# Two-layer gated sequence mixer with a chunked bidirectional delta-rule scan

A Trainium2 kernel in raw Bass, and a series of changes to it. Each change is traced through the code, then its result is given.

The kernel runs as a series of blocks in which each engine has its own stream and, inside a block, dependencies between engines are counted semaphores. Early blocks load `xt`, normalise it and run a gated mixing layer; later blocks project the features of the second layer and store them in DRAM. `scan` then makes `NIT` = 40 trips over two sets `s`: the sync engine loads `feat[s]`, the vector engine forms running sums, the scalar engine forms exponentials and gpsimd builds most of the operands. The tensor engine goes through `STEPS`, writing step number i of set `s` to PSUM bank `4 * s + i % 4`. The scalar and vector engines empty those banks and count on `evA[s]` and `evD[s]`, which the tensor engine waits for before it reuses a bank or reads a result copied out of one.

## The inputs

The reference program's inputs, by name, type and shape:

~~~text
x: float32 [1, 1024, 1024]
c: float32 [1, 1024]
ctx: float32 [1, 256, 1024]
c_ctx: float32 [1024]
mod_w: float32 [2, 1024, 3072]
mod_b: float32 [2, 3072]
norm_pre: float32 [2, 1024]
norm_post: float32 [2, 1024]
f_w_in: float32 [1, 1024, 2048]
f_w_mix: float32 [1, 8, 128, 128]
f_b_mix: float32 [1, 1024]
f_w_out: float32 [1, 1024, 1024]
r_mu: float32 [1, 6, 1024]
r_w_in: float32 [1, 4, 1024, 1024]
r_w0: float32 [1, 2, 1024]
r_w1: float32 [1, 2, 1024, 64]
r_w2: float32 [1, 2, 64, 1024]
r_a0: float32 [1, 2, 1024]
r_a1: float32 [1, 2, 1024, 64]
r_a2: float32 [1, 2, 64, 1024]
r_v0: float32 [0, 1024]
r_v1: float32 [0, 1024, 32]
r_v2: float32 [0, 32, 1024]
r_k_k: float32 [1, 1024]
r_k_a: float32 [1, 1024]
r_r_k: float32 [1, 16, 64]
r_ln_w: float32 [1, 1024]
r_ln_b: float32 [1, 1024]
r_w_out: float32 [1, 1024, 1024]
~~~

## The kernel

This version passes the check below. Parts that the changes do not touch are left out, as marked.

~~~python
from contextlib import ExitStack
import numpy as np
import concourse.bass as bass
from concourse import mybir
F32 = mybir.dt.float32
I32 = mybir.dt.int32
ALU = mybir.AluOpType
ACT = mybir.ActivationFunctionType
P = 128
D = 1024
KT = D // P
CTX = 256
LAT = 1024
T = CTX + LAT
HD = 64
LORA = 64
NDIR = 2
CH = 128
NCH = T // CH
NCC = NCH // 2
FG = P
HALF = LAT // 2
BLK = [(0, 512), (512, 512), (1024, 256)]
RMS_EPS = 1e-6
GN_EPS = 64e-5
DECAY = float(np.exp(-0.5))
SHIFT = DECAY * CH / 2
VEC = {}
# ... lines 29 to 33 left out
NVEC = sum(v[1] for v in VEC.values())
FEATS = ("kd", "b", "negkk", "r", "v", "sw")
NF = len(FEATS)
def lat(a):
    return slice(CTX + a, CTX + LAT)
def build(nc, A):
    es = ExitStack()
    with es:
        def sem(name):
            return es.enter_context(nc.semaphore(name))
        def dram(name, shape):
            return nc.dram_tensor(name, shape, F32, kind="Internal").ap()
# ... lines 46 to 54 left out
        ps = es.enter_context(nc.psum_tensor("ps", [P, 8, 512], F32))
        vec = es.enter_context(nc.sbuf_tensor("vec", [P, NVEC], F32))
        mod = es.enter_context(nc.sbuf_tensor("mod", [P, 2, 24, 2], F32))
        pre_s = es.enter_context(nc.sbuf_tensor("pre_s", [P, 2, KT, 2], F32))
        post_s = es.enter_context(nc.sbuf_tensor("post_s", [P, 2, KT, 2], F32))
        ones = es.enter_context(nc.sbuf_tensor("ones", [P, P], F32))
        hones = es.enter_context(nc.sbuf_tensor("hones", [P, P], F32))
        ident = es.enter_context(nc.sbuf_tensor("ident", [P, P], F32))
        eps = es.enter_context(nc.sbuf_tensor("eps", [P, 4], F32))
        kam = es.enter_context(nc.sbuf_tensor("kam", [P, KT], F32))
        nkk = es.enter_context(nc.sbuf_tensor("nkk", [P, KT], F32))
        const_ready = sem("const_ready")
        def vcol(name, i, n=1):
            return vec[:, bass.ds(VEC[name][0] + i, n)]
        with ExitStack() as ph:
            wm = ph.enter_context(nc.sbuf_tensor("mod_slab", [P, 4, KT, P], F32))
            cond = ph.enter_context(nc.sbuf_tensor("cond", [P, KT, 2], F32))
            sig = ph.enter_context(nc.sbuf_tensor("cond_sig", [P, 2 * KT], F32))
# ... lines 73 to 75 left out
            NS = 48
            with nc.Block() as block:
                @block.sync
                def _(sp):
                    sp.dma_start(vec[:], A["vec"]).then_inc(vec_in, 16)
                    for s in range(4):
                        sp.dma_start(wm[:, s], A["modw"][s]).then_inc(slab_in[s], 16)
                    with sp.Fori(1, NS // 4) as i:
                        for s in range(4):
                            sp.wait_ge(mod_mm, i * 4 + (s - 3))
                            sp.dma_start(wm[:, s], A["modw"][i * 4 + s]).then_inc(slab_in[s], 16)
                @block.gpsimd
                def _(g):
# ... lines 89 to 96 left out
                    g.affine_select(out=ident[:], in_=ident[:], compare_op=ALU.not_equal, fill=1.0, base=0,
                                    pattern=[[-1, P]], channel_multiplier=1).then_inc(cst, 1)
                    g.wait_ge(cst, 8)
                    g.memset(hones[0:HD, 0:HD], 1.0).then_inc(cst, 1)
                    g.wait_ge(cst, 9)
                    g.memset(hones[HD:P, HD:P], 1.0).then_inc(cst, 1)
                @block.scalar
                def _(act):
                    act.wait_ge(vec_in, 16)
                    act.activation(sig[:], vec[:, 0:2 * KT], ACT.Sigmoid).then_inc(cond_sig, 1)
# ... lines 107 to 109 left out
                    def link(ins):
                        n[0] += 1
                        ins.then_inc(vchain, 1)
                        v.wait_ge(vchain, n[0])
# ... lines 114 to 134 left out
                def _(pe):
                    pe.wait_ge(cond_ready, 1)
                    with pe.Fori(0, NS // 4) as i:
                        for s in range(4):
                            pe.wait_ge(slab_in[s], i * 16 + 16)
                            pe.wait_ge(mod_out, i * 4 + (s - 1 if s >= 2 else 0))
                            for k in range(KT):
                                mm = pe.matmul(ps[:, s % 2, 0:2], wm[:, s, k, :], cond[:, k, :], start=k == 0, stop=k == KT - 1)
                            mm.then_inc(mod_mm, 1)
        def rms_stats(ph, tag, src, ntok, loads=None):
            blks = [(a, min(512, ntok - a)) for a in range(0, ntok, 512)]
            sq = ph.enter_context(nc.sbuf_tensor(f"sq_{tag}", [P, 2, ntok], F32))
            rstd = ph.enter_context(nc.sbuf_tensor(f"rstd_{tag}", [P, ntok], F32))
# ... lines 148 to 157 left out
            def tensor(pe):
                for k in range(KT):
# ... lines 160 to 162 left out
                    mm.then_inc(s["sq_used"], 1)
                pe.matmul(ps[:, 7, 0:2], ones[:], ones[:, 0:2], start=True, stop=True).then_inc(s["sum_ready"], 1)
            def vector(v):
                v.wait_ge(s["root"], len(blks))
                v.reciprocal(rstd[:], rstd[:]).then_inc(s["rstd_ready"], 1)
                v.wait_ge(s["rstd_ready"], 1)
            return rstd, s["rstd_ready"], scalar, tensor, vector
        def pre_norm(v, act, layer, src, rstd, rstd_ready, xn, xn_ready, h, h_ready, spill=None):
            if v is not None:
                for k in range(KT):
# ... lines 173 to 180 left out
                                       scale=pre_s[:, layer, k, c:c + 1], bias=mod[:, layer, k, c:c + 1]).then_inc(h_ready, 1)
        l0 = es.enter_context(ExitStack())
        xt = l0.enter_context(nc.sbuf_tensor("xt", [P, KT, T], F32))
        fgo = l0.enter_context(nc.sbuf_tensor("fgo", [P, KT, T], F32))
        h0 = l0.enter_context(nc.sbuf_tensor("h0", [P, KT, T], F32))
        with ExitStack() as ph:
            x_in = [sem(f"x_in{i}") for i in range(2)]
            xn = ph.enter_context(nc.sbuf_tensor("xn0", [P, 2, T], F32))
            xn_ready, h_ready = sem("xn0_ready"), sem("h0_ready")
            rstd, rr, f_act, f_pe, f_dve = rms_stats(ph, "pre0", lambda k: xt[:, k, :], T)
            with nc.Block() as block:
                @block.sync
                def _(sp):
                    for i in range(2):
                        ks = slice(i * KT // 2, (i + 1) * KT // 2)
                        sp.dma_start(xt[:, ks, :], A["xt"][ks].rearrange("k p t -> p k t")).then_inc(x_in[i], 16)
                @block.scalar
                def _(act):
                    f_act(act, lambda e, k: e.wait_ge(x_in[k // (KT // 2)], 16))
                    pre_norm(None, act, 0, None, None, None, xn, xn_ready, h0, h_ready)
                @block.tensor
                def _(pe):
                    f_pe(pe)
                @block.vector
                def _(v):
                    for i in range(2):
                        v.wait_ge(x_in[i], 16)
                    f_dve(v)
                    pre_norm(v, None, 0, lambda k: xt[:, k, :], rstd, rr, xn, xn_ready, h0, h_ready)
        with ExitStack() as ph:
            def sb(name, shape):
                return ph.enter_context(nc.sbuf_tensor(name, shape, F32))
            wi = sb("fw_slab", [P, 2, KT, P])
# ... lines 214 to 230 left out
            with nc.Block() as block:
# ... lines 232 to 246 left out
                def _(pe):
# ... lines 248 to 255 left out
                    with pe.Fori(0, KT) as g:
                        for half, win, done, b0 in ((0, w_in_u, u_mm, 0), (1, w_in_z, z_mm, 3)):
# ... lines 258 to 262 left out
                            for b, (a, n) in enumerate(BLK):
                                for k in range(KT):
                                    mm = pe.matmul(ps[:, b0 + b, 0:n], wi[:, half, k, :], h0[:, k, a:a + n], start=k == 0, stop=k == KT - 1)
                                mm.then_inc(done, 1)
                        pe.wait_ge(u_out, g * 3 + 3)
                        for q in range(NCH // 2):
# ... lines 269 to 286 left out
                def _(act):
                    for g in range(KT):
                        act.wait_ge(cwp, g + 1)
                        act.activation(cw[:, g, :], ps[:, g % 4, 0:2 * P], ACT.Copy).then_inc(cwr, 1)
                    act.wait_ge(cwr, KT)
                    with act.Fori(0, KT) as g:
                        for b, (a, n) in enumerate(BLK):
                            act.wait_ge(u_mm, g * 3 + (b + 1))
                            if b == 0:
                                act.wait_ge(ab_mm, g * 5)
                            act.activation(ub[:, a:a + n], ps[:, b, 0:n], ACT.Copy).then_inc(u_out, 1)
                        for b, (a, n) in enumerate(BLK):
                            act.wait_ge(z_mm, g * 3 + (b + 1))
# ... lines 300 to 302 left out
                        act.wait_ge(f_mm, g * 3 + 2)
                        act.activation(qs[:], ps[:, 4, :], ACT.Copy).then_inc(q_out, 1)
                @block.vector
                def _(v):
                    with v.Fori(0, KT) as g:
# ... lines 308 to 316 left out
                        v.wait_ge(q_out, g + 1)
                        v.tensor_tensor(fb[:, CTX:CTX + HALF], ps[:, 3, :], qs[:], ALU.subtract).then_inc(f_out, 1)
                        v.tensor_tensor(fb[:, CTX + HALF + 1:T][:, ::-1], ps[:, 3, 1:HALF], qs[:, 1:HALF], ALU.add).then_inc(f_out, 1)
                        v.wait_ge(f_out, g * 4 + 4)
                        v.scalar_tensor_tensor(fgo[:, g, :], fb[:], vec[:, bass.ds(g + VEC["f_b_mix"][0], 1)], zb[:, 0, :],
                                               ALU.add, ALU.mult).then_inc(fg_out, 1)
        def out_proj(ph, tag, wts, src, dst, ntok):
            blks = [(a, min(512, ntok - a)) for a in range(0, ntok, 512)]
            nb = len(blks)
            w = ph.enter_context(nc.sbuf_tensor(f"wo_{tag}", [P, 2, KT, P], F32))
            w_in = [sem(f"wo_in{i}_{tag}") for i in range(2)]
            mm_done, out_done = sem(f"o_mm_{tag}"), sem(f"o_out_{tag}")
            with nc.Block() as block:
                @block.sync
                def _(sp):
                    for s in range(2):
                        sp.dma_start(w[:, s], wts[s]).then_inc(w_in[s], 16)
                    with sp.Fori(1, KT // 2) as i:
                        for s in range(2):
                            sp.wait_ge(mm_done, i * (2 * nb) + (s - 1) * nb)
                            sp.dma_start(w[:, s], wts[i * 2 + s]).then_inc(w_in[s], 16)
# ... lines 338 to 351 left out
                def _(act):
                    with act.Fori(0, KT // 2) as i:
                        for s in range(2):
                            for b, (a, n) in enumerate(blks):
                                act.wait_ge(mm_done, i * (2 * nb) + (s * nb + b + 1))
                                act.activation(dst[:, i * 2 + s, a:a + n], ps[:, b, 0:n], ACT.Copy).then_inc(out_done, 1)
        with ExitStack() as ph:
            out_proj(ph, "l0", A["fwout"], fgo, h0, T)
        with ExitStack() as ph:
            rstd, rr, f_act, f_pe, f_dve = rms_stats(ph, "post0", lambda k: h0[:, k, :], T)
            on = ph.enter_context(nc.sbuf_tensor("on0", [P, 2, T], F32))
# ... lines 363 to 365 left out
                def _(act):
                    f_act(act, lambda e, k: None)
                @block.tensor
                def _(pe):
                    f_pe(pe)
                @block.vector
                def _(v):
                    f_dve(v)
                    for k in range(KT):
                        if k >= 2:
                            v.wait_ge(x_ready, 2 * (k - 1))
                        v.tensor_tensor(on[:, k % 2, :], h0[:, k, :], rstd[:], ALU.mult).then_inc(on_ready, 1)
                        v.wait_ge(on_ready, k + 1)
                        for c, seg in ((1, slice(0, CTX)), (0, slice(CTX, T))):
                            v.scalar_tensor_tensor(xt[:, k, seg], on[:, k % 2, seg], post_s[:, 0, k, c:c + 1], xt[:, k, seg],
                                                   ALU.mult, ALU.add).then_inc(x_ready, 1)
        with ExitStack() as ph:
            xn = ph.enter_context(nc.sbuf_tensor("xn1", [P, 2, T], F32))
# ... lines 384 to 387 left out
                def _(sp):
                    sp.dma_start(x1_d, xt[:, :, CTX:T]).then_inc(spill, 16)
                    sp.wait_ge(spill, 16)
                @block.scalar
                def _(act):
                    f_act(act, lambda e, k: None)
                    pre_norm(None, act, 1, None, None, None, xn, xn_ready, h0, h_ready)
                @block.tensor
                def _(pe):
                    f_pe(pe)
                @block.vector
                def _(v):
                    f_dve(v)
                    pre_norm(v, None, 1, lambda k: xt[:, k, :], rstd, rr, xn, xn_ready, h0, h_ready)
        GW = 64
        with ExitStack() as ph:
            nb_ = ph.enter_context(nc.sbuf_tensor("neighbours", [P, 2, T], F32))
# ... lines 405 to 410 left out
                    def link(ins):
                        n[0] += 1
                        ins.then_inc(sc_, 1)
                        v.wait_ge(sc_, n[0])
# ... lines 415 to 447 left out
        hid = lo_.enter_context(nc.sbuf_tensor("lora_hidden", [P, 2, T], F32))
        for m, (mu_i, name) in enumerate(((4, "w"), (5, "a"))):
            with ExitStack() as ph:
                mixed, f_mix = mix(ph, f"lora_{name}", mu_i, 0)
                w1 = ph.enter_context(nc.sbuf_tensor(f"lora_{name}1", [P, KT, P], F32))
# ... lines 453 to 455 left out
                    def _(sp):
                        sp.dma_start(w1[:], A["w1" if m == 0 else "a1"]).then_inc(w_in, 16)
                    @block.vector
                    def _(v):
                        f_mix(v)
                    @block.tensor
                    def _(pe):
                        pe.wait_ge(w_in, 16)
                        for k in range(KT):
                            pe.wait_ge(mixed, k + 1)
                            for b, (a, n) in enumerate(BLK):
                                mm = pe.matmul(ps[:, b, 0:n], w1[:, k, :], xt[:, k, a:a + n], start=k == 0, stop=k == KT - 1)
                        mm.then_inc(mm_done, 1)
                    @block.scalar
                    def _(act):
                        act.wait_ge(mm_done, 1)
                        for b, (a, n) in enumerate(BLK):
                            act.activation(hid[:, m, a:a + n], ps[:, b, 0:n], ACT.Tanh if m == 0 else ACT.Copy).then_inc(out_done, 1)
        with ExitStack() as ph:
            w2 = ph.enter_context(nc.sbuf_tensor("lora_up", [P, 2, P], F32))
            sw = ph.enter_context(nc.sbuf_tensor("sw_out", [P, NDIR, T], F32))
            sa = ph.enter_context(nc.sbuf_tensor("sa_out", [P, NDIR, T], F32))
# ... lines 478 to 536 left out
        with ExitStack() as ph:
            def sb(name, shape):
                return ph.enter_context(nc.sbuf_tensor(name, shape, F32))
# ... lines 540 to 547 left out
            NL = 17
# ... lines 549 to 565 left out
                def _(pe):
                    for k in range(KT):
                        pe.wait_ge(mixed, k + 1)
                    with pe.Fori(0, KT) as j:
                        project(pe, w_in, w, k_mm, k_out, xt, BLK, j)
                        pe.wait_ge(sq_rdy, j + 1)
                        pe.wait_ge(root, j * 3)
                        for b, (a, n) in enumerate(BLK):
                            mm = pe.matmul(ps[:, 3 + b, 0:n], hones[:], sq[:, a:a + n], start=True, stop=True)
                        mm.then_inc(n_mm, 1)
                @block.scalar
                def _(act):
                    with act.Fori(0, KT) as j:
                        for b, (a, n) in enumerate(BLK):
                            act.wait_ge(k_mm, j * 3 + (b + 1))
                            if b == 0:
                                act.wait_ge(chain, j * NL)
                            act.activation(kn[:, a:a + n], ps[:, b, 0:n], ACT.Copy).then_inc(k_out, 1)
                        act.wait_ge(n_mm, j + 1)
                        for b, (a, n) in enumerate(BLK):
                            act.activation(inv[:, a:a + n], ps[:, 3 + b, 0:n], ACT.Sqrt).then_inc(root, 1)
                @block.gpsimd
                def _(g):
                    with g.Fori(0, KT) as j:
                        g.wait_ge(chain, j * NL + 1)
                        g.tensor_tensor(sq[:], kk0[:], kk0[:], ALU.mult).then_inc(sq_rdy, 1)
# ... lines 592 to 596 left out
                        def link(ins, wait=True):
                            n[0] += 1
                            ins.then_inc(chain, 1)
                            if wait:
                                v.wait_ge(chain, j * NL + n[0])
# ... lines 602 to 626 left out
        with ExitStack() as ph:
            def sb(name, shape):
                return ph.enter_context(nc.sbuf_tensor(name, shape, F32))
# ... lines 630 to 635 left out
                def _(sp):
                    with sp.Fori(0, KT) as j:
                        sp.wait_ge(v_mm, j * 3)
                        sp.dma_start(w[:], A["rwin"][j + 2 * KT]).then_inc(w_in, 16)
                        sp.wait_ge(v_out, j * 3 + 3)
                        sp.wait_ge(v_rev, j * 2 + 2)
                        for d in range(NDIR):
                            sp.dma_start(fe_v[j, :, FEATS.index("v"), d], vo[:, d].rearrange("p (c t) -> p c t", t=CH)).then_inc(v_st, 16)
                    sp.wait_ge(v_st, KT * 32)
                @block.tensor
                def _(pe):
                    for k in range(KT):
                        pe.wait_ge(mixed, k + 1)
                    with pe.Fori(0, KT) as j:
                        project(pe, w_in, w, v_mm, v_out, xt, BLK, j)
                @block.scalar
                def _(act):
                    with act.Fori(0, KT) as j:
                        for b, (a, n) in enumerate(BLK):
                            act.wait_ge(v_mm, j * 3 + (b + 1))
                            if b == 0:
                                act.wait_ge(v_st, j * 32)
                            act.activation(vo[:, 0, a:a + n], ps[:, b, 0:n], ACT.Copy).then_inc(v_out, 1)
                @block.vector
                def _(v):
                    f_mix(v)
                    with v.Fori(0, KT) as j:
                        v.wait_ge(v_out, j * 3 + 3)
                        for ins in rev_copy(v, vo[:, 1], vo[:, 0]):
                            ins.then_inc(v_rev, 1)
        LB = [(CTX, 512), (CTX + 512, 512)]
        with ExitStack() as ph:
            def sb(name, shape):
                return ph.enter_context(nc.sbuf_tensor(name, shape, F32))
# ... lines 670 to 676 left out
            with nc.Block() as block:
                @block.sync
                def _(sp):
                    with sp.Fori(0, KT) as j:
# ... lines 681 to 683 left out
                        sp.dma_start(ks[:], ks_d[j]).then_inc(kv_in, 16)
                        sp.dma_start(vn[:].rearrange("p (c t) -> p c t", t=CH), fe_v[j, :, FEATS.index("v"), 0, 2:NCH]).then_inc(kv_in, 16)
                        sp.wait_ge(r_out, j * 2 + 2)
                        sp.wait_ge(r_rev, j * 2 + 2)
                        for d in range(NDIR):
                            sp.dma_start(fe_v[j, :, FEATS.index("r"), d], ro[:, d].rearrange("p (c t) -> p c t", t=CH)).then_inc(r_st, 16)
                        sp.wait_ge(b_out, j + 1)
                        sp.dma_start(bv_d[j], bv[:]).then_inc(b_st, 16)
# ... lines 692 to 705 left out
                def _(act):
                    with act.Fori(0, KT) as j:
                        for b, (a, n) in enumerate(LB):
                            act.wait_ge(r_mm, j * 2 + (b + 1))
                            if b == 0:
                                act.wait_ge(r_st, j * 32)
                                act.wait_ge(rkc, j * 2)
                            act.activation(ro[:, 0, a:a + n], ps[:, b, 0:n], ACT.Copy).then_inc(r_out, 1)
                @block.vector
                def _(v):
# ... lines 716 to 718 left out
                    with v.Fori(0, KT) as j:
# ... lines 720 to 724 left out
                        v.wait_ge(rkc, j * 2 + 1)
                        v.tensor_scalar(rk[:], rk[:], vec[:, bass.ds(j + VEC["r_k"][0], 1)], None, ALU.mult).then_inc(rkc, 1)
                        v.wait_ge(b_mm, j + 1)
                        v.wait_ge(b_st, j * 16)
                        v.tensor_tensor(bv[:].rearrange("p (b t) -> p b t", b=2), ps[:, 3:5, :], vn[:].rearrange("p (b t) -> p b t", b=2),
                                        ALU.mult).then_inc(b_out, 1)
        with ExitStack() as ph:
            def sb(name, shape):
                return ph.enter_context(nc.sbuf_tensor(name, shape, F32))
# ... lines 734 to 739 left out
                def _(sp):
                    with sp.Fori(0, KT) as j:
                        sp.wait_ge(g_mm, j * 2)
                        sp.dma_start(w[:], A["rwin"][j + 3 * KT]).then_inc(w_in, 16)
                        sp.wait_ge(g_out, j * 2 + 2)
                        sp.dma_start(gz_d[j], go[:]).then_inc(g_st, 16)
                    sp.wait_ge(g_st, KT * 16)
                @block.tensor
                def _(pe):
                    for k in range(KT):
                        pe.wait_ge(mixed, k + 1)
                    with pe.Fori(0, KT) as j:
                        project(pe, w_in, w, g_mm, g_out, xt, LB, j)
                @block.scalar
                def _(act):
                    with act.Fori(0, KT) as j:
                        for b in range(2):
                            act.wait_ge(g_mm, j * 2 + (b + 1))
                            act.wait_ge(g_out, j * 2)
                            act.activation(gs[:, b * 512:(b + 1) * 512], ps[:, b, :], ACT.Sigmoid).then_inc(g_sig, 1)
                @block.vector
                def _(v):
                    f_mix(v)
                    with v.Fori(0, KT) as j:
                        for b in range(2):
                            v.wait_ge(g_sig, j * 2 + (b + 1))
                            v.wait_ge(g_st, j * 16)
                            v.tensor_tensor(go[:, b * 512:(b + 1) * 512], gs[:, b * 512:(b + 1) * 512], ps[:, b, :], ALU.mult).then_inc(g_out, 1)
# ... lines 768 to 770 left out
        gl = fin.enter_context(nc.sbuf_tensor("gated", [P, KT, LAT], F32))
        with ExitStack() as ph:
            def sb(name, shape):
                return ph.enter_context(nc.sbuf_tensor(name, shape, F32))
# ... lines 775 to 778 left out
            NL = 9
            b2 = lambda t: t[:].rearrange("p (b t) -> p b t", b=2)
            with nc.Block() as block:
                @block.sync
                def _(sp):
                    with sp.Fori(0, KT) as j:
                        sp.wait_ge(chain, j * NL)
                        for d in range(NDIR):
                            sp.dma_start(yi[:, d].rearrange("p (c t) -> p c t", t=CH), y_v[j, :, d, 2:NCH]).then_inc(y_in, 16)
                        sp.dma_start(bi[:], bv_d[j]).then_inc(bg_in, 16)
                        sp.dma_start(gi[:], gz_d[j]).then_inc(bg_in, 16)
# ... lines 790 to 801 left out
                def _(act):
                    with act.Fori(0, KT) as j:
                        act.wait_ge(chain, j * NL + 2)
                        act.activation(sq[:], yc[:], ACT.Square).then_inc(sqr, 1)
                        act.wait_ge(v_mm, j + 1)
                        act.activation(b2(sd_), ps[:, 2:4, :], ACT.Sqrt, scale=1.0 / HD, bias=eps[:, 1:2]).then_inc(root, 1)
                @block.vector
                def _(v):
                    with v.Fori(0, KT) as j:
                        n = [0]
                        def link(ins):
                            n[0] += 1
                            ins.then_inc(chain, 1)
                            v.wait_ge(chain, j * NL + n[0])
# ... lines 816 to 830 left out
        ol = fin.enter_context(nc.sbuf_tensor("o_last", [P, KT, LAT], F32))
        with ExitStack() as ph:
            out_proj(ph, "l1", A["rwout"], gl, ol, LAT)
        with ExitStack() as ph:
            rstd, rr, f_act, f_pe, f_dve = rms_stats(ph, "post1", lambda k: ol[:, k, :], LAT)
            x1 = ph.enter_context(nc.sbuf_tensor("x1", [P, KT, LAT], F32))
            x_in, on_ready, o_ready, st = sem("x1_in"), sem("on1_ready"), sem("out_ready"), sem("out_stored")
            with nc.Block() as block:
                @block.sync
                def _(sp):
                    sp.dma_start(x1[:], x1_d).then_inc(x_in, 16)
                    for k in range(KT):
                        sp.wait_ge(o_ready, k + 1)
                        sp.dma_start(A["out"][k], x1[:, k, :]).then_inc(st, 16)
                    sp.wait_ge(st, KT * 16)
                @block.scalar
                def _(act):
                    f_act(act, lambda e, k: None)
                @block.tensor
                def _(pe):
                    f_pe(pe)
                @block.vector
                def _(v):
                    f_dve(v)
                    v.wait_ge(x_in, 16)
                    for k in range(KT):
                        v.tensor_tensor(ol[:, k, :], ol[:, k, :], rstd[:], ALU.mult).then_inc(on_ready, 1)
                        v.wait_ge(on_ready, k + 1)
                        v.scalar_tensor_tensor(x1[:, k, :], ol[:, k, :], post_s[:, 1, k, 0:1], x1[:, k, :],
                                               ALU.mult, ALU.add).then_inc(o_ready, 1)
LEVELS = (2, 4, 8, 16, 32, 64)
STEPS = ["at", "a", "akt", "tok1", "tok2", "rbt", "rkt", "t2", "lv"]
for _k in LEVELS:
    STEPS += ([f"t{_k}"] if _k > 2 else []) + ([f"m{_k}"] if _k < 64 else []) + [f"mt{_k}"]
STEPS += ["wt", "sa", "y", "st"]
NSTEP = len(STEPS)
EMPTIED = {n: "D" for n in STEPS}
EMPTIED.update({n: "A" for n in ["at", "tok1", "tok2", "lv", "sa", "y", "mt64"] + [f"m{k}" for k in LEVELS if k < 64]})
A_ORDER = [n for n in STEPS if EMPTIED[n] == "A"]
D_ORDER = [n for n in STEPS if EMPTIED[n] == "D"]
D_ORDER.insert(D_ORDER.index("a") + 1, "mt2_init")
# ... lines 872 to 874 left out
def scan(nc, es, sem, ps, ident, eps, fe_d, y_d):
    NIT = KT * NCC
    U = 4
    ph = es.enter_context(ExitStack())
    def sb(name, shape, dt=F32):
        return ph.enter_context(nc.sbuf_tensor(name, shape, dt))
# ... lines 881 to 890 left out
    TT = {k: big(f"TT{k}_") for k in LEVELS}
    LV, SA = ([sb(f"{n}{s}", [P, U, HD]) for s in two] for n in ("LV", "SA"))
    Y = [sb(f"Y{s}", [P, NDIR, CH]) for s in two]
# ... lines 894 to 897 left out
    ml = {k: sb(f"mask{k}", [P, CH], I32) for k in (1,) + LEVELS}
    mt1 = sb("mask1t", [P, CH], I32)
    tick = sb("tick", [P, 2 * len(D_ORDER)])
    mstrict, mincl = sb("mask_strict", [P, CH], I32), sb("mask_incl", [P, CH], I32)
    ld, cumr, cumxr, expr, xp, rtr, pes, evA, evD, yst = ([sem(f"{n}{s}") for s in two] for n in (
        "feat_in", "cum_ready", "cumx_ready", "exp_ready", "operands_ready", "rt_ready", "step_done", "act_emptied", "dve_emptied", "y_stored"))
    init, msk = sem("scan_init"), sem("mask_ready")
    NA, ND = len(A_ORDER), len(D_ORDER)
    NXP = 9
    def emptied(eng, s, it, name):
        if name in D_ORDER:
            eng.wait_ge(evD[s], it * ND + (D_ORDER.index(name) + 1))
        else:
            eng.wait_ge(evA[s], it * NA + (A_ORDER.index(name) + 1))
    def done(eng, s, it, name):
        eng.wait_ge(pes[s], it * NSTEP + (STEPS.index(name) + 1))
    def bank(s, name):
        return 4 * s + STEPS.index(name) % 4
    def psv(s, name, n=CH):
        return ps[:, bank(s, name), 0:U * n].rearrange("p (u t) -> p u t", u=U)
    bc = lambda m: m[:].unsqueeze(1).broadcast_to([P, U, CH])
    units = [(d, h) for d in range(NDIR) for h in range(2)]
    hp = lambda h: slice(h * HD, (h + 1) * HD)
    with nc.Block() as block:
        @block.gpsimd
        def _(g):
            n = [0]
            def link(ins):
                n[0] += 1
                ins.then_inc(msk, 1)
                g.wait_ge(msk, n[0])
            for k in (1,) + LEVELS:
                m = ml[k]
                link(g.memset(m[:], 1))
                v4 = m[:].rearrange("p (b e c) -> p b e c", e=2, c=k)
                link(g.memset(v4[:, :, 1, :], 0))
                v3 = m[:].rearrange("p (b q) -> p b q", q=2 * k)
                link(g.affine_select(out=v3, in_=v3, compare_op=ALU.is_ge, fill=0, base=-k, pattern=[[-2 * k, CH // (2 * k)], [0, 2 * k]], channel_multiplier=1))
                link(g.affine_select(out=v3, in_=v3, compare_op=ALU.is_ge, fill=0, base=2 * k - 1, pattern=[[2 * k, CH // (2 * k)], [0, 2 * k]], channel_multiplier=-1))
            link(g.memset(mt1[:], 1))
            v3 = mt1[:].rearrange("p (b e) -> p b e", e=2)
            link(g.memset(v3[:, :, 0], 0))
            for m in (1, -1):
                link(g.affine_select(out=v3, in_=v3, compare_op=ALU.is_ge, fill=0, base=0, pattern=[[-2 * m, CH // 2], [0, 2]], channel_multiplier=m))
            for m, base in ((mstrict, -1), (mincl, 0)):
                link(g.memset(m[:], 1))
                link(g.affine_select(out=m[:], in_=m[:], compare_op=ALU.is_ge, fill=0, base=base, pattern=[[1, CH]], channel_multiplier=-1))
            link(g.memset(keep[:], 1.0))
            link(g.memset(keep[:].rearrange("p (j c) -> p j c", c=NCC)[:, :, NCC - 1], 0.0))
            link(g.memset(restart[:], 1.0))
# ... lines 948 to 952 left out
            for s in two:
                link(g.memset(WTz[s][:], 0.0))
                for z in (AKT[s], RBT[s], RKT[s]):
                    link(g.memset(z[:], 0.0))
                for e in [M2[s], MT2[s]] + [TT[k][s] for k in LEVELS]:
                    for u in range(U):
                        g.tensor_copy(e[:, u, :], ident[:]).then_inc(init, 1)
            g.wait_ge(init, 2 * U * 8)
            def operands(n, it):
                for s in two:
                    g.wait_ge(cumr[s], n + 1)
                    if it is not None:
                        g.wait_ge(expr[s], n * 4)
                    g.tensor_tensor(cumx[s][:], cum[s][:], feat[s][:, 5], ALU.subtract).then_inc(cumxr[s], 1)
                for s in two:
                    g.wait_ge(expr[s], n * 4 + 4)
                    if it is not None:
                        done(g, s, it, "rkt")
                    for o, f, e in ((at, 2, 1), (bt, 1, 2), (kt, 0, 2)):
                        g.tensor_tensor(o[s][:], feat[s][:, f], ex[s][:, e], ALU.mult).then_inc(xp[s], 1)
                    g.wait_ge(xp[s], n * NXP + 3)
                    for o, oz in ((at, atz), (bt, btz), (kt, ktz)):
                        for h in two:
                            g.tensor_tensor(oz[s][:, h], o[s][:], hmask[:, h:h + 1].unsqueeze(1).broadcast_to([P, NDIR, CH]),
                                            ALU.mult).then_inc(xp[s], 1)
            operands(0, None)
            with g.Fori(0, NIT) as it:
                operands(it + 1, it)
        @block.sync
        def _(sp):
            for s in two:
                sp.dma_start(feat[s][:], fe_d[s]).then_inc(ld[s], 16)
            def next_load(it, n):
                for s in two:
                    sp.wait_ge(xp[s], it * NXP + NXP)
                    sp.wait_ge(rtr[s], it * 2 + 2)
                    done(sp, s, it, "tok2")
                    sp.dma_start(feat[s][:], fe_d[n * 2 + s]).then_inc(ld[s], 16)
            with sp.Fori(0, NIT - 1) as it:
                next_load(it, it + 1)
            next_load(NIT - 1, 0)
            for s in two:
                sp.wait_ge(ld[s], 16 * (NIT + 1))
        @block.scalar
        def _(act):
            def exps(n, first=False):
                for s in two:
                    act.wait_ge(cumr[s], n + 1)
                    if not first:
                        act.wait_ge(xp[s], n * NXP)
                        act.wait_ge(rtr[s], n * 2)
                    act.activation(ex[s][:, 0], cum[s][:], ACT.Exp, scale=-DECAY, bias=eps[:, 2:3]).then_inc(expr[s], 1)
                    act.activation(ex[s][:, 2], cum[s][:], ACT.Exp, scale=DECAY, bias=eps[:, 3:4]).then_inc(expr[s], 1)
                    act.activation(pc[s][:], cum[s][:, :, CH - 1], ACT.Exp, scale=-DECAY).then_inc(expr[s], 1)
                    act.wait_ge(cumxr[s], n + 1)
                    act.activation(ex[s][:, 1], cumx[s][:], ACT.Exp, scale=-DECAY, bias=eps[:, 2:3]).then_inc(expr[s], 1)
            exps(0, True)
            dst = {"at": AT, "tok1": TOK1, "tok2": TOK2, "lv": LV, "sa": SA, "mt64": MT}
            dst.update({f"m{k}": M for k in LEVELS if k < 64})
            def empty(s, it, name):
                done(act, s, it, name)
                if name == "y":
                    act.wait_ge(yst[s], it * 16)
                    act.activation(Y[s][:], ps[:, bank(s, name), 0:NDIR * CH].rearrange("p (d t) -> p d t", d=NDIR), ACT.Copy).then_inc(evA[s], 1)
                    emptied(act, s, it, "y")
                    act.dma_start(y_d[it * 2 + s], Y[s][:]).then_inc(yst[s], 16)
                else:
                    d = dst[name][s]
                    act.activation(d[:], psv(s, name, HD if name in ("lv", "sa") else CH), ACT.Copy).then_inc(evA[s], 1)
            with act.Fori(0, NIT) as it:
                for name in A_ORDER:
                    if name in ("sa", "y"):
# ... lines 1025 to 1032 left out
            for s in two:
                act.wait_ge(yst[s], 16 * NIT)
        @block.vector
        def _(v):
            v.wait_ge(msk, 0)
            dst = {"a": (M2, ml[1]), "akt": (AKT, mstrict), "rbt": (RBT, mincl), "rkt": (RKT, mincl)}
            dst.update({f"t{k}": (TT[k], ml[k]) for k in LEVELS})
            def cumulate(n, first=False):
                for s in two:
                    v.wait_ge(ld[s], n * 16 + 16)
                    if not first:
                        v.wait_ge(expr[s], n * 4)
                    flat = lambda t: t.rearrange("p d t -> p (d t)")
                    v.tensor_tensor_scan(flat(cum[s][:]), restart[:], flat(feat[s][:, 5]), 0.0, ALU.mult, ALU.add).then_inc(cumr[s], 1)
            def r_operand(n, it=None):
                for s in two:
                    v.wait_ge(expr[s], n * 4 + 4)
                    if it is not None:
                        done(v, s, it, "y")
                    v.tensor_tensor(rt[s][:], feat[s][:, 3], ex[s][:, 0], ALU.mult).then_inc(rtr[s], 1)
                    if s == 0 or it is None:
                        v.tensor_copy(pcu[s][:], pc[s][:]).then_inc(rtr[s], 1)
                    else:
                        v.tensor_scalar(pcu[s][:], pc[s][:], keep[:, bass.ds(n, 1)], None, ALU.mult).then_inc(rtr[s], 1)
            def empty(s, it, name):
                if name == "mt2_init":
                    emptied(v, s, it, "at")
                    v.tensor_copy(tick[:, s * ND + D_ORDER.index(name):][:, 0:1], ident[:, 0:1])
                    v.copy_predicated(MT2[s][:], bc(mt1), AT[s][:]).then_inc(evD[s], 1)
                    return
                done(v, s, it, name)
                if name in dst:
                    t, m = dst[name]
                    v.tensor_copy(tick[:, s * ND + D_ORDER.index(name):][:, 0:1], ident[:, 0:1])
                    v.copy_predicated(t[s][:], bc(m), psv(s, name)).then_inc(evD[s], 1)
                elif name == "wt":
                    o = ps[:, bank(s, name), 0:NDIR * CH].rearrange("p (d t) -> p d t", d=NDIR)
                    for h in two:
                        v.tensor_copy(WTz[s][hp(h), h], o[hp(h)]).then_inc(evD[s], 1)
                elif name == "st":
                    o = ps[:, bank(s, name), 0:NDIR * HD].rearrange("p (d t) -> p d t", d=NDIR)
                    for h in two:
                        v.tensor_tensor(stmp[hp(h)], Sz[hp(h), h], o[hp(h)], ALU.add).then_inc(evD[s], 1)
                    emptied(v, s, it, "st")
                    for h in two:
                        v.tensor_tensor(Sz[hp(h), h], stmp[hp(h)], pcu[s][hp(h)].unsqueeze(2).broadcast_to([HD, NDIR, HD]), ALU.mult).then_inc(evD[s], 1)
                    emptied(v, s, it, "st_scaled")
                else:
                    v.tensor_copy(MT[s][:], psv(s, name)).then_inc(evD[s], 1)
            v.wait_ge(init, 2 * U * 8)
            v.wait_ge(msk, 4 * 7 + 4 + 4 + 5 + 3 + 2 * 4)
            cumulate(0, True)
            r_operand(0)
            with v.Fori(0, NIT) as it:
                for name in D_ORDER:
                    if name[:2] == "st" or name == "wt_head0":
                        continue
# ... lines 1090 to 1092 left out
                        cumulate(it + 1)
                for s in two:
                    empty(s, it, "st")
                r_operand(it + 1, it)
        @block.tensor
        def _(pe):
            def bank_and_results(s, it, name, reads):
                prev = STEPS.index(name) - 4
                names = ([STEPS[prev]] if prev >= 0 else []) + list(reads)
                a = max([A_ORDER.index(x) + 1 for x in names if x in A_ORDER] + [0])
                d = max([D_ORDER.index(x) + 1 for x in names if x in D_ORDER] + [0])
                if a or prev < 0:
                    pe.wait_ge(evA[s], it * NA + a)
                if d or prev < 0:
                    pe.wait_ge(evD[s], it * ND + d)
            def step(s, it, name, waits, mms):
                bank_and_results(s, it, name, waits)
                for out, l, r, st, sp_ in mms:
                    mm = pe.matmul(out, l, r, start=st, stop=sp_)
                mm.then_inc(pes[s], 1)
            def gram(s, it, name, L, R, waits=()):
                o = psv(s, name)
                step(s, it, name, waits, [(o[:, u, :], L[s][:, h, d, :], R[s][:, d, :], True, True) for u, (d, h) in enumerate(units)])
            def full(s, it, name, L, R, waits):
                o = psv(s, name)
                step(s, it, name, waits, [(o[:, u, :], L[s][:, u, :], R[s][:, u, :], True, True) for u in range(U)])
            def tr(s, it, name, pair):
                o = psv(s, name)
                bank_and_results(s, it, name, [])
                for q, src in enumerate(pair):
                    mm = pe.transpose(o[:, q, :], src, ident[:])
                mm.then_inc(pes[s], 1)
            def one(s, it, name):
                if name == "at":
                    pe.wait_ge(xp[s], it * NXP + NXP)
                    gram(s, it, name, btz, at)
                elif name == "a":
# ... lines 1130 to 1142 left out
                    full(s, it, name, AT, M2, ["at", "a"])
                elif name == "m2":
                    full(s, it, name, MT2, TT[2], ["mt2_init", "t2"])
                elif name == "mt2":
                    full(s, it, name, TT[2], MT2, [])
                elif name == "lv":
                    o = psv(s, name, HD)
                    step(s, it, name, ["akt", "tok2"], [(o[:, u, :], AKT[s][:, u, :], TOK2[s][:, 2 + d, hp(h)], True, True) for u, (d, h) in enumerate(units)])
                elif name[0] == "t":
                    k = int(name[1:])
                    full(s, it, name, AT, M, [f"m{k // 2}"])
                elif name[:2] == "mt":
                    k = int(name[2:])
                    full(s, it, name, TT[k], MT, [f"mt{k // 2}", f"t{k}"])
# ... lines 1157 to 1162 left out
                elif name == "sa":
# ... lines 1164 to 1168 left out
                    if s == 0:
                        pe.wait_ge(evD[1], it * ND)
                    else:
                        emptied(pe, 0, it, "st_scaled")
# ... lines 1173 to 1181 left out
                elif name == "st":
# ... lines 1183 to 1187 left out
                    step(s, it, name, ["sa"], mms)
            pe.wait_ge(init, 2 * U * 8)
            with pe.Fori(0, NIT) as it:
                for name in STEPS:
# ... lines 1192 to 1199 left out
def kernel(x, c, ctx, c_ctx, mod_w, mod_b, norm_pre, norm_post, f_w_in, f_w_mix, f_b_mix, f_w_out,
# ... lines 1201 to 1232 left out
    A = {k: nc.dram_tensor(f"in_{k}", a.shape, F32, kind="ExternalInput").ap() for k, a in arrays.items()}
    A["out"] = nc.dram_tensor("out", [KT, P, LAT], F32, kind="ExternalOutput").ap()
# ... lines 1235 to 1238 left out
~~~

## The check

Each version is built for the chip and then run in the instruction-level simulator with its race detector on. The run must end, and the outputs must be finite and agree with the reference within bounds. A version can fail by a data race (a PSUM bank conflict among them), a semaphore race, a deadlock, NaN or inf, wrong values, a read of memory that it has not written, or a refusal by the build. The simulator fills memory that was never written with NaN and refuses most reads of bytes that still belong to an earlier tile.

## Change 1, to the kernel above

~~~diff
--- before.py
+++ after.py
@@ -1146,8 +1146,8 @@
                 elif name == "mt2":
                     full(s, it, name, TT[2], MT2, [])
                 elif name == "lv":
-                    o = psv(s, name, HD)
-                    step(s, it, name, ["akt", "tok2"], [(o[:, u, :], AKT[s][:, u, :], TOK2[s][:, 2 + d, hp(h)], True, True) for u, (d, h) in enumerate(units)])
+                    o = psv(s, name)
+                    step(s, it, name, ["akt", "tok2"], [(o[:, u, :], AKT[s][:, u, :], TOK2[s][:, 2 + d, :], True, True) for u, (d, h) in enumerate(units)])
                 elif name[0] == "t":
                     k = int(name[1:])
                     full(s, it, name, AT, M, [f"m{k // 2}"])
~~~

The change makes the `lv` matmuls take all columns of `TOK2[s][:, 2 + d, :]` and write through `psv(s, name)` at its default width `CH`. Two things are to be checked: whether each unit's columns in the bank lie where the scalar engine's `empty` reads them through `psv(s, name, HD)`, and whether the columns copied into `LV[s]` for each unit are those of its own head `h`.

`psv(s, name)` with its default `n=CH` views columns 0 to 511 of the bank as four units of 128, so the matmuls put unit u at columns 128u to 128u + 127. These four outputs fill the 512 fp32 of one bank exactly. The scalar engine's `empty` still reads `psv(s, name, HD)` for `lv`, which is columns 0 to 255 as four units of 64. Writer and reader therefore agree only on where unit 0 begins. All columns read have been written and `done(act, s, it, name)` orders the read, so nothing is unwritten or raced.

`units` is (0,0), (0,1), (1,0), (1,1) as (d, h). `LV[s][:, 0]` gets columns 0 to 63: unit 0 with head 0, which is right. `LV[s][:, 1]` gets columns 64 to 127, which are `AKT[s][:, 0, :]` against the columns of head 1, where `AKT[s][:, 1, :]` belongs. `LV[s][:, 2]` and `LV[s][:, 3]` get columns 128 to 255, both halves of unit 1, so direction 1 never reaches `LV[s]`. Three of the four units handed on are wrong in every trip, and the outputs leave the reference.

Verdict: it gives wrong values.

Result: the version gave wrong values.

~~~text
output 0 (1, 1024, 1024): relative error 2.163e-01 (under 2e-2 is asked for); farthest at (0, 416, 886): -3.6928515434265137 for 1.541637659072876
~~~

## Change 2, to the kernel above

~~~diff
--- before.py
+++ after.py
@@ -958,26 +958,26 @@
                     for u in range(U):
                         g.tensor_copy(e[:, u, :], ident[:]).then_inc(init, 1)
             g.wait_ge(init, 2 * U * 8)
-            def operands(n, it):
+            def operands(s, n, it):
+                g.wait_ge(cumr[s], n + 1)
+                if it is not None:
+                    g.wait_ge(expr[s], n * 4)
+                g.tensor_tensor(cumx[s][:], cum[s][:], feat[s][:, 5], ALU.subtract).then_inc(cumxr[s], 1)
+                g.wait_ge(expr[s], n * 4 + 4)
+                if it is not None:
+                    done(g, s, it, "rkt")
+                for o, f, e in ((at, 2, 1), (bt, 1, 2), (kt, 0, 2)):
+                    g.tensor_tensor(o[s][:], feat[s][:, f], ex[s][:, e], ALU.mult).then_inc(xp[s], 1)
+                g.wait_ge(xp[s], n * NXP + 3)
+                for o, oz in ((at, atz), (bt, btz), (kt, ktz)):
+                    for h in two:
+                        g.tensor_tensor(oz[s][:, h], o[s][:], hmask[:, h:h + 1].unsqueeze(1).broadcast_to([P, NDIR, CH]),
+                                        ALU.mult).then_inc(xp[s], 1)
+            for s in two:
+                operands(s, 0, None)
+            with g.Fori(0, NIT) as it:
                 for s in two:
-                    g.wait_ge(cumr[s], n + 1)
-                    if it is not None:
-                        g.wait_ge(expr[s], n * 4)
-                    g.tensor_tensor(cumx[s][:], cum[s][:], feat[s][:, 5], ALU.subtract).then_inc(cumxr[s], 1)
-                for s in two:
-                    g.wait_ge(expr[s], n * 4 + 4)
-                    if it is not None:
-                        done(g, s, it, "rkt")
-                    for o, f, e in ((at, 2, 1), (bt, 1, 2), (kt, 0, 2)):
-                        g.tensor_tensor(o[s][:], feat[s][:, f], ex[s][:, e], ALU.mult).then_inc(xp[s], 1)
-                    g.wait_ge(xp[s], n * NXP + 3)
-                    for o, oz in ((at, atz), (bt, btz), (kt, ktz)):
-                        for h in two:
-                            g.tensor_tensor(oz[s][:, h], o[s][:], hmask[:, h:h + 1].unsqueeze(1).broadcast_to([P, NDIR, CH]),
-                                            ALU.mult).then_inc(xp[s], 1)
-            operands(0, None)
-            with g.Fori(0, NIT) as it:
-                operands(it + 1, it)
+                    operands(s, it + 1, it)
         @block.sync
         def _(sp):
             for s in two:
~~~

The change gives `operands` a set argument `s`, so the gpsimd engine finishes all of set 0's work before it computes `cumx[1]`. Two things are to be checked: whether `exps`, which waits on `cumxr[1]`, can always proceed without closing a cycle through `done(g, 0, it, "rkt")`, and whether each write of `cumx[s]` and the operand buffers still follows the last read of their previous contents.

In trip `it`, gpsimd now writes `cumx[0]`, waits for `expr[0]` and `done(g, 0, it, "rkt")`, and reaches `cumx[1]` afterwards. `exps(it + 1)` asks for `cumxr[1]` only once `cumr[0]` and `cumr[1]` stand at `it + 2`. Those scans need the next `feat[s]`, which `next_load` fetches after `done(sp, s, it, "tok2")`, so `tok2` of both sets has finished. `rbt` and `rkt` follow at positions 5 and 6, and their banks are freed by `a` and `akt`, which the vector engine empties; `mt2_init`, which stands between these two in `D_ORDER`, waits for `at`, which `tok2` has waited for already. Its `cumulate(it + 1)` waits for the loads and for `expr[s]` at `(it + 1) * 4`, which earlier `exps` calls supplied. Thus no printed wait makes `rkt` of set 0 need anything that stands behind the scalar engine's wait on `cumxr[1]`, and no circle closes.

The fourth `activation` of `exps` reads `cumx[s]`, and `expr[s] >= n * 4` still stands before the subtraction. `done(g, s, it, "rkt")` and `expr[s]` at `n * 4 + 4` still precede the three products, and `xp[s]` at `n * NXP + 3` the six masked ones. Every written buffer is indexed by `s`; `hmask` is shared but is only read here.

Verdict: it passes the check.

Result: the version passed the check.

## Change 3, to the kernel above

~~~diff
--- before.py
+++ after.py
@@ -1080,7 +1080,7 @@
                 else:
                     v.tensor_copy(MT[s][:], psv(s, name)).then_inc(evD[s], 1)
             v.wait_ge(init, 2 * U * 8)
-            v.wait_ge(msk, 4 * 7 + 4 + 4 + 5 + 3 + 2 * 4)
+            v.wait_ge(msk, 4 * 7 + 2 + 4 + 5 + 3 + 2 * 4)
             cumulate(0, True)
             r_operand(0)
             with v.Fori(0, NIT) as it:
@@ -1096,17 +1096,15 @@
                 r_operand(it + 1, it)
         @block.tensor
         def _(pe):
-            def bank_and_results(s, it, name, reads):
+            def step(s, it, name, waits, mms):
                 prev = STEPS.index(name) - 4
-                names = ([STEPS[prev]] if prev >= 0 else []) + list(reads)
-                a = max([A_ORDER.index(x) + 1 for x in names if x in A_ORDER] + [0])
-                d = max([D_ORDER.index(x) + 1 for x in names if x in D_ORDER] + [0])
-                if a or prev < 0:
-                    pe.wait_ge(evA[s], it * NA + a)
-                if d or prev < 0:
-                    pe.wait_ge(evD[s], it * ND + d)
-            def step(s, it, name, waits, mms):
-                bank_and_results(s, it, name, waits)
+                if prev >= 0:
+                    emptied(pe, s, it, STEPS[prev])
+                else:
+                    pe.wait_ge(evA[s], it * NA)
+                    pe.wait_ge(evD[s], it * ND)
+                for w in waits:
+                    emptied(pe, s, it, w)
                 for out, l, r, st, sp_ in mms:
                     mm = pe.matmul(out, l, r, start=st, stop=sp_)
                 mm.then_inc(pes[s], 1)
@@ -1118,7 +1116,12 @@
                 step(s, it, name, waits, [(o[:, u, :], L[s][:, u, :], R[s][:, u, :], True, True) for u in range(U)])
             def tr(s, it, name, pair):
                 o = psv(s, name)
-                bank_and_results(s, it, name, [])
+                prev = STEPS.index(name) - 4
+                if prev >= 0:
+                    emptied(pe, s, it, STEPS[prev])
+                else:
+                    pe.wait_ge(evA[s], it * NA)
+                    pe.wait_ge(evD[s], it * ND)
                 for q, src in enumerate(pair):
                     mm = pe.transpose(o[:, q, :], src, ident[:])
                 mm.then_inc(pes[s], 1)
~~~

The change lowers the vector engine's `msk` threshold by two, leaves the mask construction as it was, and replaces `bank_and_results` with separate `emptied` waits in `step` and `tr`. Two things are to be checked: whether every `link` write, the last two included, is ordered before the vector engine's first use of it, and whether the separate waits cover every bank and operand that the merged waits covered.

Each `link` increments `msk` and then makes gpsimd wait for that count, so gpsimd passes a mask write only when it has completed. The last links are the memsets of `WTz[s]`, `AKT[s]`, `RBT[s]` and `RKT[s]`, and after those of each set come the `tensor_copy` instructions that increment `init`: eight tensors (`M2`, `MT2` and six of `TT`) times `U` = 4, so 32 per set and 64 in all. The vector engine's `v.wait_ge(init, 2 * U * 8)` asks for all 64, directly ahead of the `msk` wait. The 32 of set 1 come behind every link. Lowering the threshold from 52 to 50 releases nothing sooner, and `cumulate(0, True)` finds every mask written.

The merged form took the largest `A_ORDER` and `D_ORDER` positions among the old bank's step and the reads. `emptied` waits for each of these names on `evA[s]` or `evD[s]` with the same `it * NA` or `it * ND` base, and together such waits demand the same maxima. For the four steps with `prev < 0`, both bases are still awaited, followed by the reads. `tr` passed no reads, so its bank wait is complete. All waits stand before the first matmul or transpose.

Verdict: it passes the check.

Result: the version passed the check.
